# A change to a kernel

A Trainium2 kernel in Tile for eight cores. Each change is traced through the code before it is run; then its result is given, and at the end why.

## The inputs

From the reference program:

~~~python
D_MODEL = 2048
BATCH = 1
SEQ = 256
DEPTH = 1
CHUNK = 64
N_META = 16
D_MIX = D_MODEL
D_POOL = D_MIX // 2
POOL_WINDOWS = (2, 4, 8, 16)
N_POOL_GROUPS = len(POOL_WINDOWS)
POOL_GROUP = D_POOL // N_POOL_GROUPS
D_ATT = D_MIX - D_POOL
HEAD_DIM = 128
N_HEADS = D_ATT // HEAD_DIM
D_IN = D_POOL + 3 * D_ATT + N_HEADS
D_FF = ((8 * D_MODEL // 3 + 255) // 256) * 256
Q_BLOCK = 128
EPS = 1e-6
kernel_name = "hymba_pool_fox_macaron_block"
_drawn_inputs = setup_float32
def setup_float32(seed: int = 0) -> dict:
    key = jax.random.key(0)
    ks = jax.random.split(key, 20)
    f32 = jnp.float32
    def nrm(k, shape, s):
        return jax.random.normal(k, shape, f32) * s
    def gain(k, shape):
        return 1.0 + 0.05 * jax.random.normal(k, shape, f32)
    return {
        "x": jax.random.normal(ks[0], (BATCH, SEQ, D_MODEL), f32),
        "meta_tokens": nrm(ks[1], (N_META, D_MODEL), 1.0),
        "ffn1_norm": gain(ks[2], (DEPTH, D_MODEL)),
        "ffn1_w_gate": nrm(ks[3], (DEPTH, D_MODEL, D_FF), D_MODEL ** -0.5),
        "ffn1_w_up": nrm(ks[4], (DEPTH, D_MODEL, D_FF), D_MODEL ** -0.5),
        "ffn1_w_down": nrm(ks[5], (DEPTH, D_FF, D_MODEL), D_FF ** -0.5),
        "mix_norm": gain(ks[6], (DEPTH, D_MODEL)),
        "w_in": nrm(ks[7], (DEPTH, D_MODEL, D_IN), D_MODEL ** -0.5),
        "b_forget": jax.random.uniform(ks[8], (DEPTH, N_HEADS), f32, minval=1.0, maxval=5.0),
        "q_norm": gain(ks[9], (DEPTH, HEAD_DIM)),
        "k_norm": gain(ks[10], (DEPTH, HEAD_DIM)),
        "pool_w": nrm(ks[11], (DEPTH, N_POOL_GROUPS, POOL_GROUP, POOL_GROUP), POOL_GROUP ** -0.5),
        "pool_scale": 1.0 + 0.1 * jax.random.normal(ks[12], (DEPTH, D_POOL), f32),
        "w_out": nrm(ks[13], (DEPTH, D_MIX, D_MODEL), D_MIX ** -0.5),
        "ffn2_norm": gain(ks[14], (DEPTH, D_MODEL)),
        "ffn2_w_gate": nrm(ks[15], (DEPTH, D_MODEL, D_FF), D_MODEL ** -0.5),
        "ffn2_w_up": nrm(ks[16], (DEPTH, D_MODEL, D_FF), D_MODEL ** -0.5),
        "ffn2_w_down": nrm(ks[17], (DEPTH, D_FF, D_MODEL), D_FF ** -0.5),
    }
def setup_float32(seed=0):
    import zlib
    import numpy as np
    out = dict(_drawn_inputs(seed))
    spreads = {}
    factors = {'q_norm': 6.121, 'k_norm': 6.045, 'ffn2_norm': 3.357}
    for name, (base, spread) in spreads.items():
        noise = np.random.default_rng([zlib.crc32(name.encode()), seed]).standard_normal(out[name].shape)
        drawn = base * np.exp(spread * noise) if base else spread * noise
        out[name] = __import__('jax').numpy.asarray(drawn.astype(out[name].dtype))
    for name, factor in factors.items():
        out[name] = (out[name] * factor).astype(out[name].dtype)
    return out
def setup_inputs():
    return {k: jnp.asarray(v).astype(jnp.bfloat16) for k, v in setup_float32(0).items()}
~~~

## The kernel

This version passes the check below.

~~~python
import ml_dtypes
import numpy as np
import concourse.bass as bass
import concourse.tile as tile
from concourse import masks, mybir
from concourse.kernels.custom_comms.operand import get_peer_info
from concourse.libnrt import PhysicalAddress, logical_to_physical_core_id
BF = mybir.dt.bfloat16
F32 = mybir.dt.float32
F32R = mybir.dt.float32r
AF = mybir.ActivationFunctionType
OP = mybir.AluOpType
ET = mybir.EngineType
CORES = ("core_a", "core_b", "hbm")
GROUPS = [list(range(8))]
D = 2048
T = 272
NM = 16
S = 256
FF = 704
EPS = 1e-6
BIG = 1e30
KT = 16
HO = (0, 144)
HW = (144, 128)
LN_EXP = "natural_log_exp_and_others"
SILU = "silu_and_others"
def input_shard_spec():
    return {
        "ffn1_w_gate": (None, None, CORES),
        "ffn1_w_up": (None, None, CORES),
        "ffn1_w_down": (None, CORES, None),
        "ffn2_w_gate": (None, None, CORES),
        "ffn2_w_up": (None, None, CORES),
        "ffn2_w_down": (None, None, CORES),
        "w_out": (None, None, CORES),
        "pool_w": (None, ("core_a", "core_b"), None, "hbm"),
        "pool_scale": (None, CORES),
    }
def _tables():
    bf = ml_dtypes.bfloat16
    q = np.arange(128)[:, None]
    k = np.arange(T)[None, :]
    mask = np.zeros((128, 144 + T), np.float32)
    mask[:, 0:144] = np.where(k <= NM + q, 0.0, BIG)[:, 0:144]
    mask[:, 144:] = np.where(k <= 144 + q, 0.0, BIG)
    full = np.zeros((8, T, S), np.float32)
    sel = np.zeros((8, 72, 384), np.float32)
    for core in range(8):
        w = (2, 4, 8, 16)[core // 2]
        for j in range(S):
            t = j + NM
            full[core, t - w + 1 : t + 1, j] += 1.0 / w
            full[core, t, j] -= 1.0
        for r in range(8):
            sel[core, r * 9 + 8, 0:128] = 1.0
            sel[core, r * 9 + core, 128:256] = 1.0
            sel[core, r * 9 + 8, 256:384] = 128.0 * EPS / D
    band = np.zeros((8, 128, 4, 128), np.float32)
    band[:, :, 0] = full[:, 0:128, 0:128]
    band[:, 0:16, 1] = full[:, 128:144, 0:128]
    band[:, 0:16, 2] = full[:, 128:144, 128:256]
    band[:, :, 3] = full[:, 144:272, 128:256]
    return mask.astype(bf), band.astype(bf), sel
def kernel(tc, ins, outs):
    nc = tc.nc
    with tc.manual_schedule(engines={ET.PE, ET.Activation, ET.DVE, ET.SP}):
        _body(tc, nc, ins, outs[0])
def _body(tc, nc, ins, out):
    pe, dve, act, pool, sp = nc.tensor, nc.vector, nc.scalar, nc.gpsimd, nc.sync
    pid = sp.partition_id()
    pidp = pool.partition_id()
    pidd = dve.partition_id()
    mask, band, sel = _tables()
    d_mask = nc.inline_tensor(mask, name="mask_tab")
    d_band = nc.inline_tensor(band, name="band_tab")
    d_sel = nc.inline_tensor(sel, name="sel_tab")
    SYNC = mybir.DependencyInfo(mybir.DependencyClass.Sync, mybir.DependencyReason.DATA)
    last = []
    def wload(o, i, after=None, depth=3, q=None):
        x = (q or sp).dma_start(out=o, in_=i)
        if depth and len(last) >= depth:
            tc.add_manual_dep(x.ins, last[-depth].ins.name, SYNC, reason="pace")
        if after is not None:
            tc.add_manual_dep(x.ins, after.ins.name, SYNC, reason="turn")
        last.append(x)
    def sload(o, i):
        x = pool.dma_start(out=o, in_=i)
        tc.add_manual_dep(x.ins, last[12].ins.name, SYNC, reason="turn")
    with (
        tc.sbuf_pool(name="sb", bufs=1) as sb,
        tc.sbuf_pool(name="wk", bufs=2) as wk,
        tc.psum_pool(name="ps", bufs=6) as ps,
        tc.psum_pool(name="pt", bufs=2) as pt,
    ):
        xrow = sb.tile([128, 2, D], BF, name="xrow", tag="late")
        xmeta = sb.tile([16, D], BF, name="xmeta", tag="lateh")
        nrm = sb.tile([16, 128], BF, name="nrm")
        xv = ins["x"][0].rearrange("(b p) d -> p b d", p=128)
        def load_x(c, q=None):
            cs = slice(c * 512, c * 512 + 512)
            wload(xrow[:, :, cs], xv[:, :, cs], depth=0, q=q)
        load_x(0, act)
        wload(xmeta[:], ins["meta_tokens"][:, :], depth=0, q=act)
        wload(nrm[:], ins["ffn1_norm"][0].rearrange("(k p) -> k p", p=128), depth=0, q=act)
        act.preload_act_table_set(LN_EXP)
        hidr = sb.tile([128, 40 * S], BF, name="hidr")
        warm = hidr[:, 0:512]
        dve.memset(warm, 0.0)
        ident = sb.tile([128, 128], BF, name="ident")
        masks.make_identity(nc, ident[:])
        ident = ident[:]
        ones = sb.tile([128, 128], BF, name="ones")
        dve.memset(ones[:], 1.0)
        onesf = sb.tile([128, 128], F32R, name="onesf")
        dve.memset(onesf[:].bitcast(F32), 1.0)
        epst = sb.tile([128, 1], F32, name="epst")
        dve.memset(epst[:], EPS)
        eps2 = sb.tile([128, 1], F32, name="eps2")
        dve.memset(eps2[:], EPS * EPS)
        ssq = sb.tile([128, 15], F32, name="ssq")
        dve.memset(ssq[:], 0.0)
        wf = sb.tile([128, 2, 128], BF, name="wf")
        dve.memset(wf[:], 0.0)
        sq1 = sb.tile([128, 128], BF, name="sq1")
        dve.memset(sq1[:], 0.0)
        dve.memset(sq1[:, 8:9], 1.0)
        gu = {}
        def gu_tiles(n):
            gu[n] = [sb.tile([128, 4, 2 * FF], BF, name=f"{n}_gu{c}", tag=f"wgu{c}") for c in range(4)]
            g = ins[n + "_w_gate"][0].rearrange("(k p) f -> p k f", p=128)
            u = ins[n + "_w_up"][0].rearrange("(k p) f -> p k f", p=128)
            return g, u
        g1_, u1_ = gu_tiles("ffn1")
        for c in range(4):
            for kk in (slice(0, 2), slice(2, 4)):
                kd = slice(c * 4 + kk.start, c * 4 + kk.stop)
                wload(gu["ffn1"][c][:, kk, 320:FF], g1_[:, kd, 320:FF], depth=0)
                wload(gu["ffn1"][c][:, kk, FF + 320 :], u1_[:, kd, 320:FF], depth=0)
            if c < 3:
                load_x(c + 1)
        for c in range(4):
            kd = slice(c * 4, c * 4 + 4)
            wload(gu["ffn1"][c][:, :, FF : FF + 320], u1_[:, kd, 0:320], depth=0)
        for c in range(2):
            kd = slice(c * 4, c * 4 + 4)
            wload(gu["ffn1"][c][:, :, 0:320], g1_[:, kd, 0:320], depth=0)
        xsl = sb.tile([128, 2, 256], BF, name="xsl")
        xslm = sb.tile([16, 256], BF, name="xslm")
        sload(xsl[:], ins["x"][0, :, bass.ds(pidp * 256, 256)].rearrange("(b p) d -> p b d", p=128))
        sload(xslm[:], ins["meta_tokens"][:, bass.ds(pidp * 256, 256)])
        sload(wf[:, :, 0:8], ins["w_in"][0, bass.ds(pidp * 256, 256), 4096:4104].rearrange("(m p) f -> p m f", p=128))
        for c in range(2, 4):
            kd = slice(c * 4, c * 4 + 4)
            wload(gu["ffn1"][c][:, :, 0:320], g1_[:, kd, 0:320], depth=0)
        rows = sb.tile([16, 128], BF, name="rows")
        dve.memset(rows[:], 0.0)
        sload(rows[0:2, :], ins["mix_norm"][0, bass.ds(pidp * 256, 256)].rearrange("(m p) -> m p", p=128))
        sload(rows[2:4, :], ins["ffn2_norm"][0, bass.ds(pidp * 256, 256)].rearrange("(m p) -> m p", p=128))
        sload(rows[4:5, :], ins["q_norm"][:, :])
        sload(rows[5:6, :], ins["k_norm"][:, :])
        sload(rows[6:7, :], ins["pool_scale"][:, :])
        wd1 = sb.tile([128, 5, D], BF, name="wd1", tag="wd1")
        wd1h = sb.tile([128, 1280], BF, name="wd1h", tag="wd1h")
        wd1v = ins["ffn1_w_down"][0]
        wload(wd1h[0:64, 0:768], wd1v[640:704, 0:768], depth=0)
        wload(wd1h[64:128, 0:768], wd1v[640:704, 768:1536], depth=0)
        wload(wd1h[0:64, 768:1280], wd1v[640:704, 1536:2048], depth=0)
        for j in (3, 4, 0, 1, 2):
            wload(wd1[:, j], wd1v[j * 128 : j * 128 + 128], depth=0)
        def dn_tiles(n, tag):
            return (
                sb.tile([128, 5, 8, 256], BF, name=tag, tag=tag),
                sb.tile([128, 4, 256], BF, name=tag + "h", tag=tag + "h"),
            )
        def load_dn(n, tiles):
            w = ins[n + "_w_down"][0].rearrange("(r f) c -> f r c", r=8)
            for j in range(5):
                wload(tiles[0][:, j], w[j * 128 : j * 128 + 128])
            wload(tiles[1][0:64], w[640:704, 0:4])
            wload(tiles[1][64:128], w[640:704, 4:8])
        bfr = sb.tile([1, 1], BF, name="bfr")
        sload(bfr[:], ins["b_forget"][:, bass.ds(pidp, 1)])
        selt = sb.tile([72, 384], F32R, name="selt")
        sload(selt[:], d_sel[bass.ds(pidp, 1), :, :].rearrange("o p t -> p (o t)"))
        maskt = sb.tile([128, 144 + T], BF, name="maskt")
        sload(maskt[:], d_mask[:, :])
        bandt = sb.tile([128, 4, 128], BF, name="bandt")
        sload(bandt[:], d_band[bass.ds(pidp, 1), :, :, :].rearrange("o p b t -> p (o b) t"))
        def warmup(n):
            for _ in range(n):
                p = ps.tile([128, 512], F32, name="pwarm", tag="acc")
                pe.matmul(p[:], warm[:, 0:128], warm, start=True, stop=True)
        warmup(6)
        gT = sb.tile([128, 16], F32, name="gT")
        p0 = pt.tile([128, 16], BF, name="p0", tag="t")
        pe.transpose(p0[:], nrm[:], ident[0:16, 0:16])
        dve.tensor_copy(gT[:], p0[:])
        xT = sb.tile([128, KT, T], BF, name="xT", tag="xT")
        p0 = pt.tile([128, KT, 16], BF, name="pmeta", tag="t")
        for k in range(KT):
            pe.transpose(p0[:, k, :], xmeta[:, k * 128 : k * 128 + 128], ident[0:16, 0:16])
        dve.tensor_tensor(xT[:, :, 0:16], p0[:], gT[:].unsqueeze(2).to_broadcast([128, KT, 16]), op=OP.mult)
        def trans_chunk(c, fill=0):
            for k in range(c * 4, c * 4 + 4):
                trans(k, fill)
        def trans(k, fill=0):
            if True:
                ks = slice(k * 128, k * 128 + 128)
                p = pt.tile([128, S], BF, name="ptx", tag="t")
                pe.transpose(p[:, 0:128], xrow[:, 0, ks], ident)
                pe.transpose(p[:, 128:256], xrow[:, 1, ks], ident)
                warmup(fill)
                if k % 2 == 0 or k > 4 and k % 4 == 3:
                    dve.tensor_scalar(xT[:, k, 16:], p[:], gT[:, k : k + 1], None, op0=OP.mult)
                else:
                    act.activation(xT[:, k, 16:], p[:], AF.Copy, scale=gT[:, k : k + 1])
        def gcol(i):
            return 640 if i < 0 else i * 128
        def ucol(i):
            return 768 + i * 128
        colA = [gcol(3), gcol(4), ucol(2), ucol(3), ucol(4)]
        accA = []
        def mm_chunk(c, ks=range(4)):
            for k in (c * 4 + i for i in ks):
                for i, col in enumerate(colA):
                    pe.matmul(accA[i][:], gu["ffn1"][c][:, k - c * 4, col : col + 128], xT[:, k, :], start=k == 0, stop=k == KT - 1)
        junk = sb.tile([128, D], BF, name="junk", tag="wo")
        def xsq(b, q):
            cs = slice(q * 512, q * 512 + 512)
            i = 7 + b * 4 + q
            act.activation(junk[:, cs], xrow[:, b, cs], AF.Square, accum_out=ssq[:, i : i + 1])
        junk2 = sb.tile([16, D], BF, name="junk2", tag="pw")
        def msq(q):
            cs = slice(q * 512, q * 512 + 512)
            dve.scalar_tensor_tensor(junk2[:, cs], xmeta[:, cs], 1.0, xmeta[:, cs], op0=OP.mult, op1=OP.mult, accum_out=ssq[0:16, 3 + q : 4 + q])
        trans(0, 1)
        trans(1)
        trans(2)
        accA += [ps.tile([128, T], F32, name=f"accA{i}", tag="acc") for i in range(5)]
        sq_at = {0: ((0, 0),), 1: ((1, 0),), 2: ((0, 1),), 3: ((1, 1),), 5: ((0, 2),), 6: ((1, 2),), 8: ((0, 3),), 9: ((1, 3),)}
        for k in range(14):
            mm_chunk(k // 4, (k % 4,))
            if k < 13:
                trans(k + 3)
            for b, q in sq_at.get(k, ()):
                xsq(b, q)
            if k in (1, 3, 5, 7):
                msq(k // 2)
        dve.tensor_reduce(ssq[:, 0:3], ssq[:, 3:15].rearrange("p (b q) -> p b q", q=4), axis=mybir.AxisListType.X, op=OP.add)
        act.activation(ssq[:, 0:3], ssq[:, 0:3], AF.Ln, scale=1.0 / D, bias=epst[:, 0:1])
        act.activation(ssq[:, 0:3], ssq[:, 0:3], AF.Exp, scale=-0.5)
        act.preload_act_table_set(SILU)
        mm_chunk(3, range(2, 4))
        rb1 = sb.tile([128, T], F32, name="rb1")
        prb = pt.tile([128, T], F32, name="prb", tag="t")
        for col, n_, idx in ((0, 16, 0), (16, 128, 1), (144, 128, 2)):
            dg = wk.tile([128, 128], F32R, name="dg", tag=("z", "rr", "sc")[idx], bufs=1)
            dve.tensor_scalar(dg[:, 0:n_], ident[:, 0:n_], ssq[:, idx : idx + 1], None, op0=OP.mult)
            pe.matmul(prb[:, col : col + n_], onesf[:], dg[:, 0:n_], start=True, stop=True)
        dve.tensor_copy(rb1[:], prb[:])
        lo, hi = slice(0, 64), slice(64, 128)
        def proj(n, col, rhs, W, ks=range(KT), p=None):
            if p is None:
                p = ps.tile([128, W], F32, name="pgu", tag="acc")
            for k in ks:
                pe.matmul(p[:], gu[n][k // 4][:, k % 4, col : col + 128], rhs(k), start=k == ks_first, stop=k == ks_last)
            return p
        ks_first, ks_last = 0, KT - 1
        def sw(cc, dst, src, sem):
            inc = cc.remote_dma_broadcast_einops(dst, src, remote_sem=sem, repeat="R p f -> S p R f")
            cc.wait_inc(sem, inc, acquire=[dst])
            return cc.last_trigger
        def ranks(arm):
            rank, node = arm.logical % 8, arm.node_id_4
            return rank, lambda r: PhysicalAddress.from_phys(logical_to_physical_core_id(arm.logical - rank + r, node), node_id=node)
        def gather0(cc, dst, src, sem):
            for arm in tc.SwitchCoreId([ET.Pool], n=128):
                rank, core = ranks(arm)
                to = core(0)
                masks_ = [get_peer_info(core(r), to).peer_dma_mask for r in range(8)]
                cc.remote_dma(dst[:, rank], src, remote_sem=sem, pid=to.pnc, routing_id=to.rid, dma_engine_mask=masks_[rank])
                if rank == 0:
                    cc.wait_inc(sem, sum(m.bit_count() for m in masks_), acquire=[dst])
        hid = hidr[:].rearrange("p (j r t) -> p j r t", j=5, r=8)
        def xchg(side, h, m):
            o = side * 4352 + (m * 1152 if h == 0 else 2304 + m * 1024)
            return hidr[:, o : o + 8 * HW[h]].rearrange("p (r t) -> p r t", r=8)
        hgA = sb.tile([128, 2, 8, 144], BF, name="hgA")
        hgB = sb.tile([128, 2, 8, 128], BF, name="hgB")
        hgh = (hgA, hgB)
        stA = sb.tile([72, 144], F32R, name="stA")
        stB = sb.tile([72, 128], F32R, name="stB")
        sth = (stA, stB)
        class Glu:
            def __init__(self, cc, rb, W, off, sems, nm):
                self.cc, self.rb, self.W, self.off, self.sems, self.nm = cc, rb, W, off, sems, nm
                self.g = {}
                self.u = {}
                self.inc = 0
            def _u(self, i):
                if i not in self.u:
                    self.u[i] = wk.tile([128, self.W], BF, name=f"u{self.nm}", tag="u", bufs=7)
                return self.u[i]
            def gate(self, i, p):
                self.g[i] = wk.tile([128, self.W], BF, name=f"g{self.nm}", tag="g", bufs=4)
                dve.tensor_tensor(self.g[i][:], p[:], self.rb[:], op=OP.mult)
            def up(self, i, p):
                dve.tensor_tensor(self._u(i)[hi], p[lo], self.rb[lo], op=OP.mult)
                dve.tensor_tensor(self._u(i + 1)[lo], p[hi], self.rb[hi], op=OP.mult)
            def mixed(self, p):
                self.g[5] = wk.tile([128, self.W], BF, name=f"gh{self.nm}", tag="gh", bufs=2)
                dve.tensor_tensor(self.g[5][lo], p[lo], self.rb[lo], op=OP.mult)
                dve.tensor_tensor(self._u(0)[lo], p[hi], self.rb[hi], op=OP.mult)
            def make(self, i, o):
                n_ = 128 if i < 5 else 64
                s1 = wk.tile([128, self.W], BF, name="s1", tag="s1")
                act.activation(s1[0:n_], self.g[i][0:n_], AF.Silu)
                dve.tensor_tensor(o[0:n_], s1[0:n_], self.u[i][0:n_], op=OP.mult)
            def send(self, i):
                n_ = 128 if i < 5 else 64
                hm = wk.tile([128, self.W], BF, name="hm", tag="hm", bufs=3)
                self.make(i, hm)
                cs = slice(self.off, self.off + self.W)
                dst = hid[:, i, :, cs] if i < 5 else hidh[0:64, :, cs]
                self.inc += self.cc.remote_dma_broadcast_einops(dst, hm[0:n_], remote_sem=self.sems, repeat="R p f -> S p R f")
            def arrive(self):
                cs = slice(self.off, self.off + self.W)
                self.cc.wait_inc(self.sems, self.inc, acquire=[hid[:, :, :, cs], hidh[0:64, :, cs]])
                dve.tensor_copy(hidh[hi, 0:4, cs], hidh[lo, 4:8, cs])
        h0T = sb.tile([128, 2, T], BF, name="h0T")
        hgain = sb.tile([128, 2, T], F32, name="hgain")
        h1T = sb.tile([128, 2, T], F32, name="h1T")
        hgs = sb.tile([128, 2, T], BF, name="hgs")
        sqs = sb.tile([128, 2, T], BF, name="sqs")
        gc = sb.tile([128, 16], F32, name="gc")
        gqk = sb.tile([128, 1], F32, name="gqk")
        bcol = sb.tile([128, 1], F32, name="bcol")
        nbcol = sb.tile([128, 1], F32, name="nbcol")
        wi = sb.tile([128, 4, KT, 128], BF, name="wi", tag="late")
        wid = ins["w_in"][0].rearrange("(r m p) f -> p m r f", m=2, p=128)
        hm1 = sb.tile([128, 6, T], BF, name="hm1")
        with tc.collective(replica_groups=GROUPS, shared_outs=[hidr[:], hgA[:], hgB[:], stA[:], stB[:], wi[:]], sems=16) as cc:
            sems = cc.sems
            x1 = lambda k: xT[:, k, :]
            G = Glu(cc, rb1, T, 0, None, "1")
            G.gate(3, accA[0])
            G.up(2, accA[2])
            G.gate(4, accA[1])
            G.up(3, accA[3])
            G.make(3, hm1[:, 3, :])
            G.up(4, accA[4])
            G.make(4, hm1[:, 4, :])
            G.mixed(proj("ffn1", gcol(-1), x1, T))
            G.make(5, hm1[:, 5, :])
            dve.tensor_copy(hm1[hi, 5, :], hm1[lo, 5, :])
            G.up(0, proj("ffn1", ucol(0), x1, T))
            G.gate(0, proj("ffn1", gcol(0), x1, T))
            G.make(0, hm1[:, 0, :])
            for m in range(2):
                ms = slice(m * 128, m * 128 + 128)
                p = pt.tile([128, T], BF, name="ptx", tag="t")
                pe.transpose(p[:, 0:16], xslm[:, ms], ident[0:16, 0:16])
                pe.transpose(p[:, 16:144], xsl[:, 0, ms], ident)
                pe.transpose(p[:, 144:272], xsl[:, 1, ms], ident)
                act.copy(h0T[:, m, :], p[:])
            G.up(1, proj("ffn1", ucol(1), x1, T))
            G.gate(1, proj("ffn1", gcol(1), x1, T))
            G.make(1, hm1[:, 1, :])
            G.gate(2, proj("ffn1", gcol(2), x1, T))
            G.make(2, hm1[:, 2, :])
            act.preload_act_table_set(LN_EXP)
            wcol = (1024, 2048, 3072, 0)
            wl = [sb.tile([128, 2, 8, 256], BF, name=f"wl{b}", tag=f"wgu{b}") for b in range(2)]
            wst = sb.tile([128, 4, 8, 128], BF, name="wst", tag="wgu2")
            for c in range(4):
                src = wid[:, bass.ds(pid % 2, 1), :, bass.ds((pid // 2) * 256 + wcol[c], 256)]
                wload(wl[c // 2][:, c % 2], src.rearrange("p o r f -> p (o r) f"))
            def wi_split(c):
                mine = pidd % 2
                x = wl[c // 2][:, c % 2]
                dve.tensor_copy(wst[:, c], x[:, :, bass.ds(128 - mine * 128, 128)])
                dve.tensor_copy(wi[:, c, bass.ds(mine * 8, 8), :], x[:, :, bass.ds(mine * 128, 128)])
            def wi_swap(b):
                total = set()
                for arm in tc.SwitchCoreId([ET.Pool], n=128):
                    rank, core = ranks(arm)
                    to = core(rank ^ 1)
                    mask = get_peer_info(core(rank), to).peer_dma_mask
                    for c in (2 * b, 2 * b + 1):
                        o = (rank % 2) * 8
                        cc.remote_dma(
                            wi[:, c, o : o + 8, :], wst[:, c], remote_sem=sems[12 + b], local_sem=sems[14 + b],
                            pid=to.pnc, routing_id=to.rid, dma_engine_mask=mask,
                        )
                    total.add((2 * get_peer_info(to, core(rank)).peer_dma_mask.bit_count(), 2 * mask.bit_count()))
                ((got, sent),) = total
                cs = slice(2 * b, 2 * b + 2)
                cc.wait_inc(sems[12 + b], got, acquire=[wi[:, cs]])
                cc.wait_inc(sems[14 + b], sent, acquire_for_writing=[wst[:, cs]])
            p = pt.tile([128, 16], BF, name="pgc", tag="t")
            pe.transpose(p[:], rows[:], ident[0:16, 0:16])
            dve.tensor_copy(gc[:], p[:])
            ghalf = sb.tile([128, 2], F32, name="ghalf")
            dve.tensor_scalar(ghalf[:], gc[:, 0:2], 0.5, None, op0=OP.mult)
            for m in range(2):
                dve.tensor_scalar(hgain[:, m, :], h0T[:, m, :], gc[:, m : m + 1], None, op0=OP.mult)
            dve.scalar_tensor_tensor(gqk[:], gc[:, 4:5], -float(1.0 / np.sqrt(np.float32(128.0))), gc[:, 5:6], op0=OP.mult, op1=OP.mult)
            p = pt.tile([128, 1], F32, name="pb", tag="t")
            pe.matmul(p[:], ones[0:1, :], bfr[0:1, 0:1], start=True, stop=True)
            dve.tensor_copy(bcol[:], p[:])
            dve.tensor_scalar(nbcol[:], p[:], -1.0, None, op0=OP.mult)
            fin = sb.tile([128, 2, 8, 256], BF, name="fin", tag="xT")
            dve.memset(fin[:], 0.0)
            st2 = sb.tile([128, 2, 128], F32R, name="st2")
            dve.memset(st2[:].bitcast(F32), 0.0)
            vpA = sb.tile([128, 2, 256], BF, name="vpA")
            dve.memset(vpA[:], 0.0)
            vpB = sb.tile([128, 2, 128], BF, name="vpB")
            pbA = sb.tile([128, 256], BF, name="pbA")
            dve.memset(pbA[:], 0.0)
            pbB = sb.tile([128, T], BF, name="pbB")
            ones16 = sb.tile([128, 128], BF, name="ones16")
            dve.memset(ones16[:], 0.0)
            dve.memset(ones16[0:16, :], 1.0)
            def down1(h, m, at=0, mid=None):
                W = HW[h]
                cs = slice(HO[h], HO[h] + W)
                nb = 3
                banks = [ps.tile([128, nb, W], F32, name=f"pd{h}{m}", tag="acc") for _ in range(0, 8, nb)]
                snd = xchg(0, h, m)
                full = (3, 4, 0, 1, 2)
                def one(d, j):
                    o = banks[d // nb][:, d % nb, :]
                    col = slice(d * 256 + m * 128, d * 256 + m * 128 + 128)
                    final = d % nb == nb - 1 or d == 7
                    if j < 5:
                        pe.matmul(o, wd1[:, j, col], hm1[:, j, cs], start=False, stop=final and j == full[-1])
                    else:
                        side = hi if d // 3 == 1 else lo
                        c0 = (d % 3 + 3 * (d // 6)) * 256 + m * 128
                        pe.matmul(o, wd1h[side, c0 : c0 + 128], hm1[side, 5, cs], start=firsts[d // nb], stop=False)
                        firsts[d // nb] = False
                def evac(b):
                    lo_, hi_ = b * nb, min(8, b * nb + nb)
                    src = banks[b][:, 0 : hi_ - lo_, :]
                    if b == 1 or (b == 2 and (h, m) == (1, 1)):
                        return act.copy(snd[:, lo_:hi_], src)
                    return dve.tensor_copy(snd[:, lo_:hi_], src)
                firsts = [True] * len(banks)
                for d in (0, 3, 1, 4, 2, 5, 6, 7):
                    one(d, 5)
                if (h, m) == (0, 0):
                    for part in (full[0:4], full[4:]):
                        for d in range(8):
                            for j in part:
                                one(d, j)
                    for b in range(len(banks)):
                        end = evac(b)
                else:
                    for b in range(len(banks)):
                        for d in range(b * nb, min(8, b * nb + nb)):
                            for j in full:
                                one(d, j)
                        end = evac(b)
                        if b == at and mid is not None:
                            mid()
                sem = sems[2 * h + m]
                dst = xchg(1, h, m)
                inc = cc.remote_dma_broadcast_einops(dst, snd, remote_sem=sem, rearrange="R p S w -> S p R w")
                cc.wait_inc(sem, inc, acquire=[dst])
                return end
            def sum1(h, m, on_pe):
                rcv = xchg(1, h, m)
                if on_pe:
                    p = pt.tile([128, HW[h]], F32, name="psum1", tag="t")
                    for r in range(8):
                        pe.matmul(p[:], ident, rcv[:, r, :], start=r == 0, stop=r == 7)
                else:
                    p = wk.tile([128, HW[h]], F32, name="dsum1", tag="dsum", bufs=1)
                    dve.tensor_reduce(p[:], rcv.rearrange("p r t -> p t r"), axis=mybir.AxisListType.X, op=OP.add)
                return fin1(h, m, p)
            def fin1(h, m, p):
                cs = slice(HO[h], HO[h] + HW[h])
                tg = dve.scalar_tensor_tensor(hgs[:, m, cs], p[:], ghalf[:, m : m + 1], hgain[:, m, cs], op0=OP.mult, op1=OP.add)
                sw(cc, hgh[h][:, m], hgs[:, m, cs], sems[6 + 3 * h + m])
                dve.scalar_tensor_tensor(h1T[:, m, cs], p[:], 0.5, h0T[:, m, cs], op0=OP.mult, op1=OP.add)
                act.activation(sqs[:, m, cs], h1T[:, m, cs], AF.Square)
                dve.tensor_scalar(hgain[:, m, cs], h1T[:, m, cs], gc[:, 2 + m : 3 + m], None, op0=OP.mult)
                return tg
            def stat1(h):
                cs = slice(HO[h], HO[h] + HW[h])
                p = pt.tile([128, HW[h]], F32, name="pst", tag="t")
                for m in range(2):
                    pe.matmul(p[:], wf[:, m, :], hgs[:, m, cs], start=m == 0, stop=False)
                for m in range(2):
                    pe.matmul(p[:], sq1[:], sqs[:, m, cs], start=False, stop=m == 1)
                sts = wk.tile([9, HW[h]], F32R, name="sts", tag="sts")
                act.copy(sts[:], p[0:9, :])
                inc = cc.remote_dma_broadcast_einops(sth[h][:], sts[:], remote_sem=sems[8 + 3 * h], repeat="R p f -> S (R p) f")
                cc.wait_inc(sems[8 + 3 * h], inc, acquire=[sth[h][:]])
                return cc.last_trigger
            pw = sb.tile([128, 2, 128], BF, name="pw")
            pairx = sb.tile([128, 2, 2, 128], BF, name="pairx")
            wo = sb.tile([128, KT, 256], BF, name="wo", tag="wo")
            wov = ins["w_out"][0].rearrange("(k p) c -> p k c", p=128)
            wi_split(0)
            wi_split(1)
            wi_swap(0)
            down1(0, 0)
            e01 = down1(0, 1, 0, lambda: wi_split(2))
            wi_split(3)
            wi_swap(1)
            for c in range(4):
                wload(wo[:, c * 4 : c * 4 + 4], wov[:, c * 4 : c * 4 + 4], None if c else e01, 2)
            sum1(0, 0, False)
            down1(1, 0, 0, lambda: sum1(0, 1, False))
            down1(1, 1, 1, lambda: stat1(0))
            tg10 = sum1(1, 0, False)
            g2_, u2_ = gu_tiles("ffn2")
            def load_gu2(grp, depth, after=None):
                for c in range(4):
                    t = gu["ffn2"][c]
                    for h in range(2):
                        k2 = slice(h * 2, h * 2 + 2)
                        kd = slice(c * 4 + h * 2, c * 4 + h * 2 + 2)
                        if grp == 0:
                            wload(t[:, k2, 320:FF], g2_[:, kd, 320:FF], after, depth)
                            after = None
                            wload(t[:, k2, FF + 320 :], u2_[:, kd, 320:FF], depth=depth)
                        else:
                            wload(t[:, k2, FF : FF + 320], u2_[:, kd, 0:320], after, depth)
                            after = None
                            wload(t[:, k2, 0:320], g2_[:, kd, 0:320], depth=depth)
            zz = {}
            rb2 = {}
            kn = sb.tile([128, T], F32R, name="kn")
            cum = sb.tile([128, T], F32, name="cum")
            vp = sb.tile([128, 3, 2, 128], BF, name="vp")
            ex = sb.tile([128, 64, 128], BF, name="ex", tag="wd1")
            mixr = ex[:, 0:32].rearrange("p (h c r) f -> p h c r f", h=2, c=2)
            h2g = ex[:, 32:64].rearrange("p (h m r) f -> p h m r f", h=2, m=2)
            def win(h, m, cs):
                if not zz:
                    pass
                for c in cs:
                    if (h, c // 2) not in zz:
                        zz[h, c // 2] = ps.tile([128, 2, HW[h]], F32, name=f"pz{h}{c}", tag="acc")
                    p = zz[h, c // 2]
                    for r in range(8):
                        pe.matmul(
                            p[:, c % 2, :], wi[:, c, 8 * m + r, :], hgh[h][:, m, r, :],
                            start=m == 0 and c % 2 == 0 and r == 0, stop=m == 1 and c % 2 == 1 and r == 7,
                        )
            def stats(h):
                W = HW[h]
                p = ps.tile([128, 2, W], F32, name="psel", tag="acc")
                pe.matmul(p[:, 0, :], selt[:, 0:128], sth[h][:], start=True, stop=True)
                pe.matmul(p[:, 1, :], selt[:, 128:256], sth[h][:], start=True, stop=True)
                rb = sb.tile([128, W], F32, name=f"rb2{h}")
                act.activation(rb[:], p[:, 0, :], AF.Ln, scale=1.0 / D, bias=epst[:, 0:1])
                act.activation(rb[:], rb[:], AF.Exp, scale=-0.5)
                rb2[h] = rb
                return p
            def flog(h, p):
                W = HW[h]
                fl = wk.tile([128, W], F32, name="fl", tag="fl", bufs=1)
                dve.tensor_tensor(fl[:], p[:, 1, :], rb2[h][:], op=OP.mult)
                return fl
            def forget(h, fl):
                W = HW[h]
                cs = slice(HO[h], HO[h] + W)
                fa = wk.tile([128, W], F32, name="fa", tag="fa", bufs=1)
                mn = wk.tile([128, W], F32, name="mn", tag="mn", bufs=1)
                dve.tensor_scalar(mn[:], fl[:], bcol[:, 0:1], 0.0, op0=OP.add, op1=OP.min)
                dve.scalar_tensor_tensor(fa[:], mn[:], 2.0, fl[:], op0=OP.mult, op1=OP.subtract)
                act.activation(fa[:], fa[:], AF.Exp, bias=nbcol[:, 0:1])
                act.activation(fa[:], fa[:], AF.Ln, bias=1.0)
                return mn, fa
            def forget2(h, mn, fa):
                W = HW[h]
                cs = slice(HO[h], HO[h] + W)
                init = 0.0 if h == 0 else cum[:, 143:144]
                dve.tensor_tensor_scan(cum[:, cs], mn[:], fa[:], init, op0=OP.add, op1=OP.subtract)
            def norm1(h):
                zs = wk.tile([128, 2, HW[h]], BF, name="zs", tag="zs")
                act.activation(zs[:], zz[h, 0][:], AF.Square)
                return zs
            def norm2(h, zs):
                W = HW[h]
                p = ps.tile([128, 2, W], F32, name="pn", tag="acc")
                pe.matmul(p[:], selt[:, 256:384], sth[h][:].unsqueeze(1).to_broadcast([72, 2, W]), start=True, stop=False)
                pe.matmul(p[:], ones[:], zs[:], start=False, stop=True)
                rr = wk.tile([128, 2, W], F32, name="rr", tag="rr", bufs=1)
                act.activation(rr[:], p[:], AF.Ln, scale=1.0 / 128, bias=eps2[:, 0:1])
                act.activation(rr[:], rr[:], AF.Exp, scale=-0.5)
                return rr
            def norm3(h, rr):
                W = HW[h]
                cs = slice(HO[h], HO[h] + W)
                q0 = W - 128
                qn = sb.tile([128, 128], F32R, name=f"qn{h}")
                dve.scalar_tensor_tensor(qn[:], zz[h, 0][:, 0, q0:], gqk[:, 0:1], rr[:, 0, q0:], op0=OP.mult, op1=OP.mult)
                dve.tensor_tensor(kn[:, cs], zz[h, 0][:, 1, :], rr[:, 1, :], op=OP.mult)
                return qn
            def vp1(h):
                W = HW[h]
                t = (vpA, vpB)[h]
                dve.tensor_tensor(t[:, :, 0:W], zz[h, 1][:], rb2[h][:].unsqueeze(1).to_broadcast([128, 2, W]), op=OP.mult)
                return t
            def vp2(h, t):
                p = pt.tile([128, 4, 128], BF, name="pvt", tag="t")
                for c in range(2):
                    pe.transpose(p[:, c, :], t[:, c, 0:128], ident)
                    if h == 0:
                        pe.transpose(p[:, 2 + c, :], t[:, c, 128:256], ident)
                if h == 0:
                    dve.tensor_copy(vp[:, 0:2], p[:])
                else:
                    act.copy(vp[:, 2], p[:, 0:2])
            def pooled(h):
                p = pt.tile([128, 128], F32, name="ppool", tag="t")
                if h == 0:
                    pe.matmul(p[:], vp[:, 0, 1, :], bandt[:, 0], start=True, stop=False)
                    pe.matmul(p[:], vp[:, 1, 1, :], bandt[:, 1], start=False, stop=True)
                else:
                    pe.matmul(p[:], vp[:, 1, 1, :], bandt[:, 2], start=True, stop=False)
                    pe.matmul(p[:], vp[:, 2, 1, :], bandt[:, 3], start=False, stop=True)
                po = wk.tile([128, 128], BF, name="pooled", tag="pooled")
                act.copy(po[:], p[:])
                total = set()
                for arm in tc.SwitchCoreId([ET.Pool], n=128):
                    rank, core = ranks(arm)
                    for r in (rank, rank ^ 1):
                        to, m = core(r), get_peer_info(core(rank), core(r)).peer_dma_mask
                        cc2.remote_dma(pairx[:, h, rank % 2], po[:], remote_sem=s3[5 + h], local_sem=s3[7 + h], pid=to.pnc, routing_id=to.rid, dma_engine_mask=m)
                    total.add(sum(get_peer_info(core(r), core(rank)).peer_dma_mask.bit_count() for r in (rank, rank ^ 1)))
                assert len(total) == 1
                total = total.pop()
                cc2.wait_inc(s3[5 + h], total, acquire=[pairx[:, h]])
                cc2.wait_inc(s3[7 + h], total, acquire_for_writing=[po[:]])
            def score(h, qn):
                nk = 144 if h == 0 else T
                p = ps.tile([128, nk], F32, name="pscore", tag="acc")
                pe.matmul(p[:], ident, maskt[:, 0:144] if h == 0 else maskt[:, 144:], start=True, stop=False)
                pe.matmul(p[:], qn[:], kn[:, 0:nk], start=False, stop=True)
                sc = wk.tile([128, T], F32, name="sc", tag="sc", bufs=1)
                mx = wk.tile([128, 1], F32, name="mx", tag="mx")
                dve.tensor_tensor_reduce(sc[:, 0:nk], p[:], cum[:, 0:nk], 1.0, 3e38, op0=OP.add, op1=OP.min, accum_out=mx[:])
                pb_ = (pbA, pbB)[h]
                act.activation(pb_[:, 0:nk], sc[:, 0:nk], AF.Exp, bias=mx[:, 0:1], scale=-1.0)
                return pb_
            def probT(h, pb_):
                p = pt.tile([128, 3, 128], BF, name="ppt", tag="t")
                t = wk.tile([128, 3, 128], BF, name="prT", tag="prT")
                pe.transpose(p[:, 0, :], pb_[:, 0:128], ident)
                if h == 1:
                    pe.transpose(p[:, 1, :], pb_[:, 144:272], ident)
                pe.transpose(p[:, 2, :], pb_[:, 128:256], ident)
                n = slice(0, 3, 2 - h)
                dve.tensor_copy(t[:, n], p[:, n])
                return t
            def attend(h, t):
                p = pt.tile([128, 128], F32, name="po", tag="t")
                q = pt.tile([128, 128], F32, name="prow", tag="t")
                for i in (1, 0):
                    o = q[:] if i else p[:]
                    l = lambda b: vp[:, b, 0, :] if i == 0 else (ones16 if b == 1 else ones)[:]
                    pe.matmul(o, l(0), t[:, 0], start=True, stop=False)
                    if h == 1:
                        pe.matmul(o, l(2), t[:, 1], start=False, stop=False)
                    pe.matmul(o, l(1), t[:, 2], start=False, stop=True)
                rs = wk.tile([128, 128], F32, name="rs", tag="z", bufs=1)
                act.activation(rs[:], q[:], AF.Ln)
                act.activation(rs[:], rs[:], AF.Exp, scale=-1.0)
                return p, rs
            def attend2(h, p, rs):
                at = wk.tile([128, 128], BF, name="att", tag="att")
                tg = dve.tensor_tensor(at[:], p[:], rs[:], op=OP.mult)
                sw(cc2, mixr[:, h, 1], at[:], s2[2 + h])
                return tg
            win(0, 0, range(4))
            psA = stats(0)
            win(0, 1, (0,))
            tgB = sum1(1, 1, True)
            win(0, 1, (1,))
            zsA = norm1(0)
            win(1, 0, (0,))
            stat1(1)
            rrA = norm2(0, zsA)
            flA = flog(0, psA)
            mfA = forget(0, flA)
            win(1, 0, (1,))
            win(0, 1, (2, 3))
            sload(pw[:], ins["pool_w"][0, 0].rearrange("(m p) c -> p m c", p=128))
            load_gu2(0, 3, tg10)
        hidh = sb.tile([128, 8, S], BF, name="hidh", tag="wd1h")
        with tc.collective(replica_groups=GROUPS, shared_outs=[ex[:], pairx[:], st2[0:8], hidr[:], hidh[0:64], fin[:]], sems=19) as cc2:
            s2, s3, cc3 = cc2.sems[0:10], cc2.sems[10:19], cc2
            h2T = sb.tile([128, 2, S], F32R, name="h2T")
            h2s = sb.tile([128, 2, S], BF, name="h2s")
            sq2 = sb.tile([128, 2, S], BF, name="sq2")
            ph = {}
            rb3 = {}
            def mixmm(h):
                p = pt.tile([128, 128], F32, name="pmx", tag="t")
                for m in range(2):
                    pe.matmul(p[:], pw[:, m, :], pairx[:, h, m, :], start=m == 0, stop=m == 1)
                mx = wk.tile([128, 128], BF, name="mixo", tag="mixo")
                act.activation(mx[:], p[:], AF.Copy, scale=gc[:, 6:7])
                sw(cc2, mixr[:, h, 0], mx[:], s2[h])
            def wout(h, m, part):
                if part == 1:
                    ph[h, m] = ps.tile([128, 128], F32, name=f"ph{h}{m}", tag="acc")
                p = ph[h, m]
                for k in range(8):
                    src = mixr[:, h, part, k, :]
                    pe.matmul(p[:], wo[:, part * 8 + k, m * 128 : m * 128 + 128], src, start=part == 1 and k == 0, stop=part == 0 and k == 7)
            def fin2(h, m):
                cs = slice(h * 128, h * 128 + 128)
                c1 = slice(NM + h * 128, NM + h * 128 + 128)
                dve.scalar_tensor_tensor(h2s[:, m, cs], ph[h, m][:], gc[:, 2 + m : 3 + m], hgain[:, m, c1], op0=OP.mult, op1=OP.add)
                sw(cc2, h2g[:, h, m], h2s[:, m, cs], s2[4 + 3 * h + m])
                dve.tensor_tensor(h2T[:, m, cs], ph[h, m][:], h1T[:, m, c1], op=OP.add)
                act.activation(sq2[:, m, cs], h2T[:, m, cs], AF.Square)
            def stat2(h):
                cs = slice(h * 128, h * 128 + 128)
                p = pt.tile([128, 128], F32, name="pst2", tag="t")
                for m in range(2):
                    pe.matmul(p[:], ones[:], sq2[:, m, cs], start=m == 0, stop=m == 1)
                sts = wk.tile([1, 128], F32R, name="sts2", tag="sts2")
                act.copy(sts[:], p[0:1, :])
                inc = cc2.remote_dma_broadcast_einops(st2[0:8, h], sts[:], remote_sem=s2[6 + 3 * h], repeat="R p f -> S (R p) f")
                cc2.wait_inc(s2[6 + 3 * h], inc, acquire=[st2[0:8, h]])
            def rstd3(h):
                rb = sb.tile([128, 128], F32, name=f"rb3{h}")
                p = pt.tile([128, 128], F32, name="prs2", tag="t")
                pe.matmul(p[:], onesf[:], st2[:, h], start=True, stop=True)
                act.activation(rb[:], p[:], AF.Ln, scale=1.0 / D, bias=epst[:, 0:1])
                act.activation(rb[:], rb[:], AF.Exp, scale=-0.5)
                rb3[h] = rb
            order = list(range(0, KT, 2)) + list(range(1, KT, 2))
            ks_first, ks_last = order[0], order[-1]
            cols2 = (("u", 2), ("g", 3), ("u", 3), ("g", 4), ("u", 4))
            acc2 = {}
            def ffn2a(h, part):
                if h not in acc2:
                    b0 = ps.tile([128, 4, 128], F32, name="pgu", tag="acc")
                    b1 = ps.tile([128, 128], F32, name="pgu", tag="acc")
                    acc2[h] = [b0[:, i, :] for i in range(4)] + [b1[:]]
                for k in part:
                    for i, (kind, t) in enumerate(cols2):
                        col = gcol(t) if kind == "g" else ucol(t)
                        pe.matmul(
                            acc2[h][i], gu["ffn2"][k // 4][:, k % 4, col : col + 128], h2g[:, h, k % 2, k // 2, :],
                            start=k == order[0] and i in (0, 4), stop=k == order[-1] and i in (3, 4),
                        )
            GL = {}
            def ffn2b(h):
                GL[h] = G = Glu(cc3, rb3[h], 128, h * 128, s3[h], "2")
                for p, (kind, i) in zip(acc2[h], cols2):
                    (G.gate if kind == "g" else G.up)(i, p)
                    if kind == "u" and i > 2:
                        G.send(i)
            qA = norm3(0, rrA)
            forget2(0, *mfA)
            tvA = vp1(0)
            win(1, 1, (0, 1))
            zsB = norm1(1)
            psB = stats(1)
            vp2(0, tvA)
            rrB = norm2(1, zsB)
            prA = score(0, qA)
            flB = flog(1, psB)
            mfB = forget(1, flB)
            win(1, 0, (2, 3))
            pooled(0)
            tA_ = probT(0, prA)
            qB = norm3(1, rrB)
            forget2(1, *mfB)
            win(1, 1, (2,))
            prB = score(1, qB)
            win(1, 1, (3,))
            rsA = attend(0, tA_)
            wd2 = dn_tiles("ffn2", "late")
            tvB = vp1(1)
            tatA = attend2(0, *rsA)
            load_gu2(1, 4, tatA)
            vp2(1, tvB)
            tB_ = probT(1, prB)
            mixmm(0)
            pooled(1)
            rsB = attend(1, tB_)
            attend2(1, *rsB)
            wout(0, 0, 1)
            wout(0, 1, 1)
            wout(0, 0, 0)
            fin2(0, 0)
            wout(0, 1, 0)
            fin2(0, 1)
            mixmm(1)
            wout(1, 0, 1)
            stat2(0)
            wout(1, 1, 1)
            ffn2a(0, order[0:8])
            wout(1, 0, 0)
            fin2(1, 0)
            wout(1, 1, 0)
            fin2(1, 1)
            rstd3(0)
            ffn2a(0, order[8:16])
            stat2(1)
            load_dn("ffn2", wd2)
            identf = sb.tile([128, 128], F32R, name="identf")
            dve.tensor_copy(identf[:], ident)
            h2n = sb.tile([128, 2, 256], F32, name="h2n")
            def resid(h):
                p = pt.tile([128, 256], F32R, name="ph2", tag="t")
                for m in range(2):
                    pe.transpose(p[:, m * 128 : m * 128 + 128], h2T[:, m, h * 128 : h * 128 + 128], identf[:])
                act.copy(h2n[:, h, :], p[:])
            ffn2a(1, order[0:8])
            rstd3(1)
            act.preload_act_table_set(SILU)
            ffn2b(0)
            ffn2a(1, order[8:16])
            ffn2b(1)
            for h in range(2):
                xs = lambda k: h2g[:, h, k % 2, k // 2, :]
                G = GL[h]
                G.mixed(proj("ffn2", gcol(-1), xs, 128, order))
                G.send(5)
                for i in range(3):
                    if i < 2:
                        G.up(i, proj("ffn2", ucol(i), xs, 128, order))
                    G.gate(i, proj("ffn2", gcol(i), xs, 128, order))
                    G.send(i)
                    if h == 1 and i == 1:
                        GL[0].arrive()
                resid(h)
            GL[1].arrive()
            def down2(h, cols, p):
                bs = slice(h * 128, h * 128 + 128)
                for j in (3, 4, 0, 1, 2, 5):
                    for r in range(8 if j < 5 else 4):
                        if j < 5:
                            pe.matmul(p[:], hid[:, j, r, bs], wd2[0][:, j, r, cols], start=j == 3 and r == 0, stop=False)
                        else:
                            pe.matmul(p[:], hidh[:, r, bs], wd2[1][:, r, cols], start=False, stop=r == 3)
            for i, (h, c0, n_) in enumerate(((0, 0, 256), (1, 0, 128), (1, 128, 128))):
                cols = slice(c0, c0 + n_)
                p = ps.tile([128, n_], F32, name="pd2", tag="acc")
                down2(h, cols, p)
                fo = wk.tile([128, n_], BF, name="fo", tag=f"fo{i}", bufs=1)
                dve.scalar_tensor_tensor(fo[:], p[:], 0.5, h2n[:, h, cols], op0=OP.mult, op1=OP.add)
                gather0(cc3, fin[:, h, :, cols], fo[:], s3[2 + i])
                if c0 + n_ == 256:
                    sp.dma_start(out=out[0, h * 128 : h * 128 + 128, :], in_=fin[:, h].rearrange("p r f -> p (r f)"))
~~~

## The check

Each version is built for the chip and then run in the instruction-level simulator with its race detector on. The run must end, and the outputs must be finite and agree with the reference within bounds. A version can fail by a data race, a semaphore race, a deadlock, NaN or inf, wrong values, a read of memory that it has not written, or a refusal by the build. The simulator fills memory that was never written with NaN and refuses most reads of bytes that still belong to an earlier tile. Tile gives a tile its slot at its first write; tiles of one tag take their slots in the order in which the code first writes them, while other ready work may be reordered; a deadlock over slots is found when the kernel is built.

## Change 1, to the kernel above

~~~diff
--- before.py
+++ after.py
@@ -70,7 +70,6 @@
     pe, dve, act, pool, sp = nc.tensor, nc.vector, nc.scalar, nc.gpsimd, nc.sync
     pid = sp.partition_id()
     pidp = pool.partition_id()
-    pidd = dve.partition_id()
     mask, band, sel = _tables()
     d_mask = nc.inline_tensor(mask, name="mask_tab")
     d_band = nc.inline_tensor(band, name="band_tab")
@@ -340,6 +339,18 @@
         wi = sb.tile([128, 4, KT, 128], BF, name="wi", tag="late")
         wid = ins["w_in"][0].rearrange("(r m p) f -> p m r f", m=2, p=128)
         hm1 = sb.tile([128, 6, T], BF, name="hm1")
+        fin = sb.tile([128, 2, 8, 256], BF, name="fin", tag="pw")
+        st2 = sb.tile([128, 2, 128], F32R, name="st2")
+        vpA = sb.tile([128, 2, 256], BF, name="vpA")
+        vpB = sb.tile([128, 2, 128], BF, name="vpB")
+        pbA = sb.tile([128, 256], BF, name="pbA")
+        pbB = sb.tile([128, T], BF, name="pbB")
+        ones16 = sb.tile([128, 128], BF, name="ones16")
+        for t in (fin, st2, vpA, pbA, ones16):
+            pool.memset(t[:].bitcast(F32) if t is st2 else t[:], 0.0)
+        pool.memset(ones16[0:16, :], 1.0)
+        pidd = dve.partition_id()
+        pida = act.partition_id()
         with tc.collective(replica_groups=GROUPS, shared_outs=[hidr[:], hgA[:], hgB[:], stA[:], stB[:], wi[:]], sems=16) as cc:
             sems = cc.sems
             x1 = lambda k: xT[:, k, :]
@@ -377,10 +388,9 @@
                 src = wid[:, bass.ds(pid % 2, 1), :, bass.ds((pid // 2) * 256 + wcol[c], 256)]
                 wload(wl[c // 2][:, c % 2], src.rearrange("p o r f -> p (o r) f"))
             def wi_split(c):
-                mine = pidd % 2
                 x = wl[c // 2][:, c % 2]
-                dve.tensor_copy(wst[:, c], x[:, :, bass.ds(128 - mine * 128, 128)])
-                dve.tensor_copy(wi[:, c, bass.ds(mine * 8, 8), :], x[:, :, bass.ds(mine * 128, 128)])
+                dve.tensor_copy(wst[:, c], x[:, :, bass.ds(128 - (pidd % 2) * 128, 128)])
+                act.copy(wi[:, c, bass.ds((pida % 2) * 8, 8), :], x[:, :, bass.ds((pida % 2) * 128, 128)])
             def wi_swap(b):
                 total = set()
                 for arm in tc.SwitchCoreId([ET.Pool], n=128):
@@ -410,19 +420,6 @@
             pe.matmul(p[:], ones[0:1, :], bfr[0:1, 0:1], start=True, stop=True)
             dve.tensor_copy(bcol[:], p[:])
             dve.tensor_scalar(nbcol[:], p[:], -1.0, None, op0=OP.mult)
-            fin = sb.tile([128, 2, 8, 256], BF, name="fin", tag="xT")
-            dve.memset(fin[:], 0.0)
-            st2 = sb.tile([128, 2, 128], F32R, name="st2")
-            dve.memset(st2[:].bitcast(F32), 0.0)
-            vpA = sb.tile([128, 2, 256], BF, name="vpA")
-            dve.memset(vpA[:], 0.0)
-            vpB = sb.tile([128, 2, 128], BF, name="vpB")
-            pbA = sb.tile([128, 256], BF, name="pbA")
-            dve.memset(pbA[:], 0.0)
-            pbB = sb.tile([128, T], BF, name="pbB")
-            ones16 = sb.tile([128, 128], BF, name="ones16")
-            dve.memset(ones16[:], 0.0)
-            dve.memset(ones16[0:16, :], 1.0)
             def down1(h, m, at=0, mid=None):
                 W = HW[h]
                 cs = slice(HO[h], HO[h] + W)
@@ -505,9 +502,9 @@
             wo = sb.tile([128, KT, 256], BF, name="wo", tag="wo")
             wov = ins["w_out"][0].rearrange("(k p) c -> p k c", p=128)
             wi_split(0)
+            down1(0, 0)
             wi_split(1)
             wi_swap(0)
-            down1(0, 0)
             e01 = down1(0, 1, 0, lambda: wi_split(2))
             wi_split(3)
             wi_swap(1)
~~~

### Trace

1. The diff in order.
 - `pidd = dve.partition_id()` leaves the top of `_body`.
 - Before the first collective, `fin`, `st2`, `vpA`, `vpB`, `pbA`, `pbB` and `ones16` are created. `fin` changes tag from "xT" to "pw". Zeroing moves from DVE to `pool.memset`. `pidd` and a new `pida` (Activation) are read there.
 - `wi_split` keeps the `wst` copy on DVE and moves the `wi` half to `act.copy`.
 - The old block of tiles and DVE memsets is removed.
 - `down1(0, 0)` moves between `wi_split(0)` and `wi_split(1)`, so `wi_swap(0)` now comes after it.

2. Names. `fin`, `st2`, `vpA`, `pbA` and `ones16` are all written by the loop under their own names before any reader. `vpB` and `pbB` were not zeroed before either: `vp1(1)` writes all 128 columns of `vpB`, and the exp in `score(1)` writes all 272 of `pbB`. `pidd` and `pida` are bound before `wi_split` is called. No name is missing.

3. Operands of the new instructions. The Pool memsets write only SBUF; the Trainium skill's PSUM page bars GpSimd from PSUM alone. `ones16[0:16, :]` gets 1.0 after 0.0 on the same engine; each Q7 core serves its own 16 partitions, so core 0 does both writes of rows 0-15. `act.copy` from `wl` to `wi` is bf16 in SBUF, shape [128, 8, 128] on both sides, with offsets 0 or 8 and 0 or 128. All are legal.

4. `wi` contents. For mine = 0, `wi[:, c, 0:8]` takes columns 0:128 and `wst` takes 128:256. For mine = 1, `wi[:, c, 8:16]` takes 128:256 and `wst` takes 0:128. The peer fills the other eight slots by `wi_swap`. The values are as before, and both engines only read `wl`. The Activation write and the remote write land in disjoint halves of dimension 2.

5. Does moving `down1(0, 0)` disturb the exchange? It uses `sems[0]`, while `wi_swap(0)` uses `sems[12]` and `sems[14]`. `wi_swap(0)` still follows `wi_split(0)` and `wi_split(1)`, which write c = 0 and 1. Its first consumer is `win(0, 0, range(4))`, far later. PE work in `down1(0, 0)` needs `hm1` and `wd1`, not `wi`. Closed.

6. Space. Tag "pw" held max(`junk2` 4096, `pw` 512) = 4096 bytes; with `fin` at 2*8*256*2 = 8192 it grows by 4096. Tag "xT" stays at 16*272*2 = 8704.
 - Large sb tags: late 20480, lateh 4096, hidr 20480, wgu0-3 45056, wd1 20480, wd1h 4096, xT 8704, wo 8192, pw 8192: 139776.
 - Early tiles (nrm, ident, ones, onesf, small columns, wf, sq1, xsl, xslm, rows, bfr, selt, maskt, bandt, gT): about 7456. Running 147232.
 - rb1 1088, hgA 4608, hgB 4096, stA 576, stB 512, h0T to sqs 7616, small columns 192, hm1 3264: running 169184.
 - st2, vpA, vpB, pbA, pbB, ones16: 3872; pairx 1024; kn, cum, vp 3712; rb2 1088; qn 1024; h2T, h2s, sq2 4096; rb3 1024; identf 512; h2n 2048: running 187584.
 - wk: z, rr, sc 2752; u 3808; g 2176; gh and s1 2176; hm 768; dsum 576; sts 1152; fl, fa, mn 1728; zs 1152; pooled 512; mx 64; prT 1536; att and mixo 1024; sts2 1024; fo 1024: 21472.
 - Total 209056 against about 208 KiB. It fits, with about 3,800 bytes left.

7. Who else lives in tag "pw"? `junk2 = sb.tile([16, D], BF, name="junk2", tag="pw")` is one. `pw = sb.tile([128, 2, 128], BF, name="pw")` names no tag, so it takes the default tag from its name, "pw". The pool has `bufs=1`, so there is one slot. First writes in code order are: `junk2` (`msq(0)` at k = 1), `fin` (`pool.memset`), `pw` (`sload(pw[:], ...)` near the end of the first collective).

8. Is the handover from `junk2` to `fin` sound? The last access to `junk2` is `msq(3)` at k = 7, before the memset in code and independent of it. The memset waits for that release and proceeds.

9. Can `pw` obtain the slot from `fin`? A slot is freed after every access of its holder. The accesses to `fin` are the memset, `shared_outs=[..., fin[:]]` of cc2, `gather0(cc3, fin[:, h, :, cols], fo[:], s3[2 + i])` for i = 0, 1, 2, and `sp.dma_start(out=out[0, ...], in_=fin[:, h]...)` for h = 0 and h = 1. The last is the final output store, so the load of `pw` must wait for the end of the kernel.

10. Does the end of `fin` depend on `pw`? `mixmm(0)` runs `pe.matmul(p[:], pw[:, m, :], pairx[:, h, m, :], ...)` for m = 0 and 1. Its result `mx` is broadcast to `mixr[:, 0, 0]`. `wout(0, 0, 0)` reads that, `fin2(0, 0)` sends `h2g`, `ffn2a` and `proj` read `h2g`, and `send` fills `hid`. `down2` reads `hid`, `fo` comes from `down2`, and `gather0` writes `fo` into `fin`. The cycle is: load of `pw` → release of `fin` → output store → gather → `down2` → `wout` → `mixmm` → load of `pw`.

11. Could another order avoid it? Placing `pw` first would need a reordering of first writes within a tag, and those follow code order: the memset of `fin` is far ahead of `sload(pw[:])`. Even the reverse is not what the code writes. Under the old tag, `fin` followed `xT`, whose readers all finish with the ffn1 projections, and nothing later claimed "xT". The cycle is new and exists on every schedule.

12. Weighing. The moved splits, the operands and the space all close. The single slot of tag "pw" is held by `fin` through the output store while `pw`, needed by `mixmm`, queues behind it. This is certain and is met during slot allocation at build time, before anything is simulated. The forecast is a deadlock over slots.

Verdict before the run: it deadlocks (chance of passing: 3 in 100).

### Result

The version deadlocked.

~~~text
concourse.bass_interp.DeadlockException: Deadlock detected!
Tile pw_633 (needed by I-1560, InstDMACopy from kernel.py::87) is waiting for a slot of tag 'pw' (without tag= or offset=, a tile's tag is its name) of pool 'sb' (bufs=1); all of that tag's slots are held by fin_433.
If the tiles on a line above must be live at the same time, raise bufs= for their tag or give some of them another tag.
Core 0, ins I-1995, InstMatmult from kernel.py::705 deadlocked waiting for instruction I-1560, InstDMACopy from kernel.py::87 to complete in instruction I-1995
Core 0, ins I-1996, InstMatmult from kernel.py::705 deadlocked waiting for instruction I-1560, InstDMACopy from kernel.py::87 to complete in instruction I-1996
Core 0, ins I-1996, InstMatmult from kernel.py::705 deadlocked waiting for instruction I-1995, InstMatmult from kernel.py::705 to start in instruction I-1996
Core 0, ins I-1998, InstActivation from kernel.py::707 deadlocked waiting for instruction I-1996, InstMatmult from kernel.py::705 to complete in instruction I-1998
Core 0, ins I-1999, InstRemoteDMABroadcastHostgenTriggerAnt from kernel.py::270 deadlocked waiting for instruction I-1998, InstActivation from kernel.py::707 to complete in instruction I-1999
Core 0, ins I-2000, InstRemoteWaitInc from kernel.py::271 deadlocked waiting for instruction I-1999, InstRemoteDMABroadcastHostgenTriggerAnt from kernel.py::270 to complete in instruction I-2000
Core 0, ins I-2002, InstMatmult from kernel.py::624 deadlocked waiting for instruction I-1995, InstMatmult from kernel.py::705 to start in instruction I-2002
Core 0, ins I-2002, InstMatmult from kernel.py::624 deadlocked waiting for instruction I-1996, InstMatmult from kernel.py::705 to start in instruction I-2002
Core 0, ins I-2003, InstMatmult from kernel.py::625 deadlocked waiting for instruction I-2002, InstMatmult from kernel.py::624 to start in instruction I-2003
Core 0, ins I-2003, InstMatmult from kernel.py:
~~~

## Trying a fix

Steps 7, 9 and 10 found it: the message's pw_633 (load I-1560) waits for the one slot of tag "pw" held by fin_433, and matmuls I-1995 and I-1996 wait for I-1560. Tag "xT", which `fin` left, is free after the ffn1 projections and suits `pw`.

~~~diff
--- before.py
+++ after.py
@@ -498,5 +498,5 @@
                 cc.wait_inc(sems[8 + 3 * h], inc, acquire=[sth[h][:]])
                 return cc.last_trigger
-            pw = sb.tile([128, 2, 128], BF, name="pw")
+            pw = sb.tile([128, 2, 128], BF, name="pw", tag="xT")
             pairx = sb.tile([128, 2, 2, 128], BF, name="pairx")
             wo = sb.tile([128, KT, 256], BF, name="wo", tag="wo")
~~~

`pw` now follows only `xT`, whose last readers are the ffn1 projections; none depends on `pw`, and nothing later claims that tag. `fin` keeps the slot after `junk2`. The 512 bytes of `pw` fit in the 8704 of tag "xT", so the trace's total stays at 209056 of about 208 KiB. What remains is what the deadlock could have hidden: the Activation copy at a runtime offset and the Pool memsets. Both look legal, so a pass is likely. Chance of passing: 88 in 100.

The patched version passed the check.

The run confirms that `pw` in tag "xT" ends the deadlock and that nothing behind it fails the check; the patched version was not run on a chip. The patch cures the fault for the check and gives up no part of the change. The load of `pw` now waits for the last reader of `xT`, which the code places well before it. A tag of its own for `pw`, 512 bytes, would fit by the trace's tally.

## Why change 1 failed

The rule comes from the message: a tile without `tag=` or `offset=` has its name as its tag, and the tiles of one tag share its slots. With `bufs=1`, a tile cannot take the slot while its holder's last use depends on it.

In the kernel before the change, `fin` had `tag="xT"`, which no later tile claimed, so `pw` followed only `junk2`.

On a chip. The build stops while the instructions are being ordered, so no program exists and nothing reaches a chip.

The trace in hindsight. Steps 7, 9 and 10 decided it: the default tag of `pw`, the late release of `fin`, and the path from `mixmm` back to the output store. The message shows `fin` holding the slot while `pw` waits, as step 11 expects from the code order of the first writes. The patched version keeps the moved splits and Pool memsets, so steps 3 to 5 agree with its pass. It also keeps every tag's size, so its pass agrees with step 6 that the space suffices.

To carry over. When a tile is moved to another tag in a `bufs=1` pool, list every tile of that tag, including one that has it only by its name. Then check, for the moved tile and for every tile first written before it, that its last use does not depend on a tile of that tag first written after it.
